# A change to a kernel

A Trainium2 kernel in raw Bass. Each change is traced through the code before it is run; then its result is given, and at the end why.

## The inputs

From the reference program:

~~~python
D_MODEL = 1024
BATCH = 1
SEQ = 256
DEPTH = 2
N_A_LAYERS = DEPTH // 2
N_B_LAYERS = DEPTH - N_A_LAYERS
N_META = 16
EPS = 1e-6
NEG_INF = -1e30
D_FF = 2816
GLA_HEADS = 4
GLA_DK = D_MODEL // 2 // GLA_HEADS
GLA_DV = D_MODEL // GLA_HEADS
GLA_QK = GLA_HEADS * GLA_DK
GLA_V = GLA_HEADS * GLA_DV
GLA_RANK = 16
GLA_TAU = 16.0
GLA_IN = 2 * GLA_QK + 2 * GLA_V + GLA_RANK
CHUNK = 64
N_Q_HEADS = 16
N_KV_HEADS = 4
HEAD_DIM = 64
GROUP = N_Q_HEADS // N_KV_HEADS
WINDOW = 128
ROT_DIM = HEAD_DIM // 4
ROPE_THETA = 500000.0
DEPTH_2 = 1
HG_HEADS = 4
HG_DK = 128
HG_DV = 128
HG_KEY_WIDTH = HG_HEADS * HG_DK
HG_WIDTH = HG_HEADS * HG_DV
HG_CHUNK = 64
MB_HEADS = 8
MB_DH = 64
MB_WIDTH = MB_HEADS * MB_DH
MB_BLOCK = 256
MB_TOPK = 3
MB_QCHUNK = 16
REL_BUCKETS = 32
REL_MAX_DIST = 128
N_GROUPS = 4
EXPERTS_PER_GROUP = 8
N_EXPERTS = N_GROUPS * EXPERTS_PER_GROUP
TOP_K = 2
EXPERT_HIDDEN = 512
MOE_BLOCK = 128
DN_ALPHA = (2.0 * DEPTH_2) ** 0.25
DN_BETA = (8.0 * DEPTH_2) ** -0.25
def setup_inputs(seed=0):
    out = dict(first_inputs(seed))
    for name, value in second_inputs(seed + 1).items():
        if name != "x":
            out[name + "_2"] = value
    return out
def setup_inputs(seed=0):
    import zlib
    import numpy as np
    out = dict(_drawn_inputs(seed))
    spreads = {}
    factors = {'gla_norm': 2.706,
     'kv_norm': 3.182,
     'swa_sinks': 8.0,
     'b_in_2': 8.0,
     'lb_logits_2': 7.995,
     'hg_norm_g_2': 3.565,
     'rel_bias_2': 3.22,
     'b_group_2': 38.335,
     'b_expert_2': 24.197,
     'ln2_b_2': 2.809}
    for name, (base, spread) in spreads.items():
        noise = np.random.default_rng([zlib.crc32(name.encode()), seed]).standard_normal(out[name].shape)
        drawn = base * np.exp(spread * noise) if base else spread * noise
        out[name] = __import__('jax').numpy.asarray(drawn.astype(out[name].dtype))
    for name, factor in factors.items():
        out[name] = (out[name] * factor).astype(out[name].dtype)
    return out
~~~

## The kernel

This version passes the check below. Parts that the changes do not touch are left out, as marked.

~~~python
from contextlib import ExitStack
import numpy as np
import concourse.bass as bass
from concourse import mybir
F32 = mybir.dt.float32
F32R = mybir.dt.float32r
I32 = mybir.dt.int32
U32 = mybir.dt.uint32
ALU = mybir.AluOpType
ACT = mybir.ActivationFunctionType
AX = mybir.AxisListType.X
P = 128
D = 1024
KT = D // P
SEQ = 256
META = 16
TA = SEQ + META
FF = 2816
FT = FF // P
EPS = 1e-6
LN_EPS = 1e-5
GH, GDK, GDV, CH = 4, 128, 256, 64
RANK = 16
NEG = -1e30
ALPHA = float(2.0 ** 0.25)
NE, EH = 32, 512
ARENA = 19008
SLOTS = 64
QUAD = 4 * SLOTS
MAXB = NE + 2 * SEQ // SLOTS
SWA_ROW = P + SEQ + 2 * META
MOBA_ROW = P + SEQ
RAW = 2
PARTS = 4
UNIT = 2 * KT * P
OUT_UNIT = FT * P
# ... lines 37 to 42 stand in the diff
                  ("swa0", P + META), ("swa1", SEQ + META), ("ninf", SEQ), ("onehot", 384)):
    C_COLS[_name] = (sum(n for _, n in C_COLS.values()), _n)
NC_COLS = sum(n for _, n in C_COLS.values())
LEVELS = [64, 32, 16, 8, 4, 2, 1, 0]
P_COLS = {}
for _name, _n in (("gains", 96), ("kv_norm", KT), ("b_gate", GH), ("gla_norm", 2), ("w_lr", KT * RANK),
                  ("w_gate", GH * GDK), ("b_in", 44), ("lb_logits", 8), ("hg_norm", 4), ("ln1_g", KT), ("ln1_b", KT),
                  ("w_route", KT * 36), ("b_route", 36), ("rel_bias", 8), ("sinks", 32)):
    P_COLS[_name] = (sum(n for _, n in P_COLS.values()), _n)
NP_COLS = sum(n for _, n in P_COLS.values())
def constants():
    c = {k: np.zeros((P, n), np.float32) for k, (_, n) in C_COLS.items()}
    i = np.arange(P)
    c["ident"][i, i] = 1
    c["ones"][:] = 1
    d = i % 64
    part = np.where(d < 8, i + 8, i - 8)
    m = i[d < 16]
    c["rot"][part[m], m] = 1
    s, t = i[:, None], i[None, :]
    c["pairmask"][:] = (s // CH == t // CH) & (s <= t)
    c["upper"][:] = s < t
    c["iota"][:] = np.arange(2 * SLOTS)
    col = np.arange(TA)
    c["reset_g"][:] = col % CH != 0
    c["reset_h"][:] = np.arange(SEQ) % P != 0
    inv = np.float32(500000.0) ** (-np.arange(0, 16, 2, dtype=np.float32) / np.float32(16))
    pos = np.where(col < SEQ, col + META, col - SEQ).astype(np.float32)
    ang = pos[None, :] * inv[d % 8][:, None]
    c["cos"][:] = np.where((d < 16)[:, None], np.cos(ang), 1)
    c["sin"][:] = np.where((d < 8)[:, None], -np.sin(ang), np.where((d < 16)[:, None], np.sin(ang), 0))
    own = np.where(t <= s, 0, NEG)
    c["swa0"][:, :P] = own
    c["swa1"][:, :P] = np.where(t > s, 0, NEG)
    c["swa1"][:, P:2 * P] = own
    c["ninf"][:, :] = np.where(np.arange(SEQ)[None, :] <= P + s, 0, NEG)
    dist = 255 - np.arange(384)
    dd = np.maximum(dist, 1).astype(np.float32)
    log_part = 16 + (np.log(dd / np.float32(16)) / np.float32(np.log(8.0)) * np.float32(16)).astype(np.int32)
    bucket = np.where(dist < 16, dist, np.minimum(log_part, 31))
    c["onehot"][:32] = (bucket[None, :] == np.arange(32)[:, None]) & (dist >= 0)[None, :]
    table = np.concatenate([c[k] for k in C_COLS], axis=1)
    levels = np.zeros((P, len(LEVELS), P), np.float32)
    for n, h in enumerate(LEVELS):
        if h:
            levels[:, n] = (s // (2 * h) == t // (2 * h)) & (s % (2 * h) < h) & (t % (2 * h) >= h)
        else:
            levels[:, n] = s == t
# ... lines 91 to 102 left out
    def at(self, i, it=0, body=0):
        b = self.banks[i % len(self.banks)]
        return b, self.base[b] + i // len(self.banks) + it * (body // len(self.banks))
def two_blocks(nc, xT, w_units, w_out_units, w_gate_up, w_down, table, levels, params, rows, out):
    ctx = ExitStack()
    with ctx:
        def sb(name, shape, dt=F32):
            return ctx.enter_context(nc.sbuf_tensor(name, shape, dt))
        def sem(name):
            return ctx.enter_context(nc.semaphore(name))
# ... lines 113 to 130 left out
        with before_moe as early:
            def eb(name, shape, dt=F32):
                return early.enter_context(nc.sbuf_tensor(name, shape, dt))
# ... lines 134 to 140 left out
        late = sb("late", [P, 3 * PIECE])
        m_low = sb("m_low", [P, 2 * D], F32R)
        moe = sb("moe", [P, RAW * OUT_UNIT + 2 * PARTS * HALF + ARENA - 7 * PIECE - 2 * D])
        soon = sb("soon", [P, 4 * PIECE])
        meta_i = sb("meta_i", [1, MAXB + 8], I32)
        ps = [ctx.enter_context(nc.psum_tensor(f"ps{b}", [P, 512], F32)) for b in range(8)]
        ln1_rows = nc.dram_tensor("ln1_rows", [1, 2 * D], F32, kind="Internal").ap()
        bias_rows = nc.dram_tensor("bias_rows", [8, P * 384], F32, kind="Internal").ap()
        def C(name, a=0, b=None, parts=slice(0, P)):
            at, n = C_COLS[name]
            return cst[parts, at + a:at + (n if b is None else b)]
        def W(name, a=0, b=None, parts=slice(0, P)):
            at, n = P_COLS[name]
            return par[parts, at + a:at + (n if b is None else b)]
        def gain(g, m, table=par):
            at = P_COLS["gains"][0] if table is par else 0
            return table[:, at + g * KT + m:at + g * KT + m + 1]
        place = [0]
        def room(n):
# ... lines 160 to 166 left out
        m_lg, m_lb = zg[:, 0:D], zg[:, D:2 * D]
# ... lines 168 to 183 left out
        g_v = room(2 * D)
        g_vm = room(D)
        g_r = zg
        g_b = room(GH * TA)
        g_att = g_b
        g_sq = room(2 * GH * TA)
        g_e1, g_e2 = g_sq[:, 0:GH * TA], g_sq[:, GH * TA:2 * GH * TA]
        g_o = room(KT * TA)
        g_e0, g_k = g_o[:, 0:GH * TA], g_o[:, GH * TA:2 * GH * TA]
        g_kw, g_q = room(GH * TA), room(GH * TA)
        g_kwT = room(GH * 384)
        g_s = room(GH * 4 * GDV)
        g_dec = room(GH * 4)
        g_lr = room(TA)
        place[0] = 0
        s_q = room(KT * SEQ)
        s_t = room(2 * SEQ)
        s_o = room(KT * SEQ)
        a_p = [room(2 * SWA_ROW) for _ in range(3)]
        a_pT = [room(1280) for _ in range(2)]
        place[0] = 0
        b_sga, b_sgb = zg, room(KT * SEQ)
        b_sg = room(4 * SEQ)
        b_p = room(8 * SEQ)
        b_kf, b_q = b_p[:, 0:4 * SEQ], b_p[:, 4 * SEQ:8 * SEQ]
        b_b, b_e, b_qk = (room(4 * SEQ) for _ in range(3))
        b_bo, b_sq = b_b, b_qk
        b_v, b_mv = room(2 * 512), room(2 * 512)
        b_mq, b_mk = room(4 * SEQ), room(4 * SEQ)
        b_bias = room(8 * SEQ)
        b_att = room(3 * 512)
        b_a = room(4 * SEQ)
        b_lv = room(len(LEVELS) * P)
        b_rows = room(2 * 512)
        b_pT = [arena[:, place[0] - 2 * 1024 + i * 768:place[0] - 2 * 1024 + (i + 1) * 768] for i in range(2)]
        b_ps = [b_p[:, 0:2 * MOBA_ROW], b_p[:, 2 * MOBA_ROW:4 * MOBA_ROW], b_att[:, 0:2 * MOBA_ROW]]
        place[0] = 0
        def moe_room(n):
            at = place[0]
            place[0] += n
            assert place[0] <= moe.shape[1], place[0]
            return moe[:, at:at + n]
        at = C_COLS["reset_g"][0]
        m_g, m_b = cst[:, at:at + D], cst[:, at + D:at + 2 * D]
        m_r = par
        r_, at_ = {}, 64
        for name, n in (("lg", 72), ("gl", 8), ("gt", 8), ("g1", 8), ("ge", 8), ("em", 64), ("tmp", 64), ("tmp2", 64), ("o1", 64),
                        ("o2", 64), ("gtop", 2), ("top1", 2), ("top2", 2), ("place", 2), ("ev", 2), ("pg", 2),
                        ("w1", 2), ("w2", 2), ("dest", 4), ("cnt", 32), ("nb", 32), ("end", 32), ("beg", 32),
                        ("eb", MAXB - NE), ("e64", 32), ("cmp", (MAXB - NE) * 32)):
            r_[name] = m_r[:, at_:at_ + n]
            at_ += n
        assert at_ <= NP_COLS, at_
        m_P = x_lo[:, 512:512 + 2 * QUAD]
        m_xT = moe_room(KT * QUAD)
        m_PW = moe_room(8 * P)
        m_t = [moe_room(QUAD) for _ in range(4)] + [kT[:, i, 0:QUAD] for i in range(2)]
        m_zero, m_alpha = moe_room(P), moe_room(P)
# ... lines 242 to 251 stand in the diff
        b_br = arena[:, 2 * FT * TA:2 * FT * TA + 8 * 384]
        consts_in, params_in, x_in, levels_in, rows_in, ln2_in = (
            sem(n) for n in ("consts_in", "params_in", "x_in", "levels_in", "rows_in", "ln2_in"))
        bias_out, bias_in, out_stored = sem("bias_out"), sem("bias_in"), sem("out_stored")
        full = [sem(f"full{b}") for b in range(8)]
# ... lines 257 to 264 stand in the diff
        sq_made, sq_used, std_made = sem("sq_made"), sem("sq_used"), sem("std_made")
        squared, sums_made = sem("squared"), sem("sums_made")
        eps_set, eps_made, turned_back = sem("eps_set"), sem("eps_made"), sem("turned_back")
        xhi_made, scaled = sem("xhi_made"), sem("scaled")
        gate_silu, hid_made = sem("gate_silu"), sem("hid_made")
        x_ready, h_ready = sem("x_ready"), sem("h_ready")
        act_chain, dve_chain = sem("act_chain"), sem("dve_chain")
        soft_made, decay_in, decay_made = (sem(n) for n in ("soft_made", "decay_in", "decay_made"))
        q_roped, neg_max, exp_made, p_ready = (sem(n) for n in ("q_roped", "neg_max", "exp_made", "p_ready"))
        lb_in, lb_exp = sem("lb_in"), sem("lb_exp")
        hg_arg, hg_ln, lvl_in, lvl_exp, lvl_ready = (
            sem(n) for n in ("hg_arg", "hg_ln", "lvl_in", "lvl_exp", "lvl_ready"))
        ln1_out, ln1_in, ln1_cols, stats_made, ln_std, x_scale, x2_gained, x2_ready = (
            sem(n) for n in ("ln1_out", "ln1_in", "ln1_cols", "stats_made", "ln_std", "x_scale", "x2_gained", "x2_ready"))
        route_in, route_exp, m_ready, table_ready = (
            sem(n) for n in ("route_in", "route_exp", "m_ready", "table_ready"))
        rows_lo, g_full, g_made = sem("rows_lo"), sem("g_full"), sem("g_made")
        p_made, pw_made, pw_turned, parts_made, moved = (
            sem(n) for n in ("p_made", "pw_made", "pw_turned", "parts_made", "moved"))
        y_ready, y_zeroed, silu_made, y_done = (sem(n) for n in ("y_ready", "y_zeroed", "silu_made", "y_done"))
        fin_var, fin_std, out_ready = (sem(n) for n in ("fin_var", "fin_std", "out_ready"))
        units, uses = Stream(), [0] * 8
        MAIN = [0, 1, 2, 3]
        G_INDEX = {0: 0, 1: 2, 2: 3, 3: 5}
        plan = {}
        def ffn_plan(n):
            plan[f"in{n}"] = (units.take(FT), Tiles(uses, MAIN, 2 * FT))
            plan[f"out{n}"] = (units.take(KT), Tiles(uses, MAIN, KT))
        def tiles(name, banks, n):
            plan[name] = Tiles(uses, banks, n)
        tiles("stat0", [7], 1)
        tiles("rconst", [6], 1)
        tiles("bias", [4, 5], 8)
        ffn_plan(0)
        tiles("stat1", [7], 1)
        tiles("stat2", [7], 1)
        tiles("lr", [4], 1)
        plan["r"] = (units.take(4), Tiles(uses, MAIN, 8))
        tiles("gate", [4, 5, 6, 7], 4)
        plan["v"] = (units.take(4), Tiles(uses, MAIN, 12))
        plan["k"] = (units.take(2), Tiles(uses, MAIN, 4))
        plan["q"] = (units.take(2), Tiles(uses, MAIN, 4))
        tiles("att", [0, 1, 2, 3], 4)
        tiles("kwT", [4, 5, 6, 7], 4)
        tiles("kv", list(range(8)), 12)
        tiles("o", list(range(8)), 8)
        tiles("gst", MAIN, 4)
        plan["gout"] = (units.take(4), Tiles(uses, MAIN, 8))
# ... lines 313 to 353 left out
        N_UNITS = units.n
# ... lines 355 to 357 left out
        def n_units_of(key):
            first = plan[key][0]
            return min([v[0] for v in plan.values() if isinstance(v, tuple) and v[0] > first] + [N_UNITS]) - first
        keys = [key for key, val in plan.items() if isinstance(val, tuple)]
        in_memory = [key for key in keys if key != "hi"]
        in_memory.insert(in_memory.index("mk") + 1, "hi")
        rows_at, next_row = {}, [0, 0]
        for key in in_memory:
            kind = int(key.startswith("out"))
            rows_at[key] = next_row[kind]
            next_row[kind] += n_units_of(key)
        runs = []
        for key in keys:
            kind, row, first, n = int(key.startswith("out")), rows_at[key], plan[key][0], n_units_of(key)
            last = runs[-1] if runs else None
            if last and last[0] == kind == 0 and last[2] + last[3] == first and last[1] + last[3] == row:
                runs[-1] = (0, last[1], last[2], last[3] + n)
            else:
                runs.append((kind, row, first, n))
        is_out = [False] * N_UNITS
        for kind, _, first, n in runs:
            for u in range(first, first + n):
                is_out[u] = bool(kind)
        def half_size(u):
            return HALF if is_out[u] else UNIT // 2
        def raw_slot(u, a, n):
            return raw[:, (u % RAW) * OUT_UNIT + a:(u % RAW) * OUT_UNIT + a + n]
        def part(w, c, a, n):
            return w[:, (c % PARTS) * HALF + a:(c % PARTS) * HALF + a + n]
        @block.sync
        def _(sp):
            sp.dma_start(h[:, :], xT).then_inc(x_in, 16)
            sp.dma_start(par[:, :], params).then_inc(params_in, 16)
            def load(kind, row, u, it=0):
                n = OUT_UNIT if kind else UNIT
                src = (w_out_units if kind else w_units)[bass.ds(row + RAW * it, 1), :, :]
                if not isinstance(it, int) or u >= RAW:
                    sp.wait_ge(lo_made, 2 * (u - RAW) + 2 + 2 * RAW * it)
                sp.dma_start(raw_slot(u, 0, n), src.rearrange("a p n -> (a p) n")).then_inc(landed[u % RAW], 16)
            last_units = plan["wo"][0]
            for kind, row, first, n in runs:
                head = RAW if first == 0 else 0
                tail = first + n - last_units if first <= last_units < first + n else 0
                for j in range(head):
                    load(kind, row + j, first + j)
                if head:
                    sp.dma_start(cst[:, :], table).then_inc(consts_in, 16)
                row, first, n = row + head, first + head, n - head - tail
                with sp.Fori(0, n // RAW) as it:
                    for j in range(RAW):
                        load(kind, row + j, first + j, it)
# ... lines 409 to 447 stand in the diff
        @block.gpsimd
        def _(pool):
            for i in (6, 7):
                pool.wait_ge(evac[plan["bias"].at(i)[0]], plan["bias"].at(i)[1] + 1)
            for i in range(8):
                pool.dma_start(bias_rows[i, :].rearrange("(p n) -> p n", p=P),
                               b_br[:, i * 384:(i + 1) * 384]).then_inc(bias_out, 16)
            pool.wait_ge(bias_out, 8 * 16)
            for i, name in enumerate(("ln1_g", "ln1_b")):
                at, n = P_COLS[name]
                with nc.allow_non_contiguous_dma(reason="two rows of gains"):
                    pool.dma_start(ln1_rows[0, i * D:(i + 1) * D].rearrange("(m p) -> p m", p=P),
                                   params[:, at:at + n]).then_inc(ln1_out, 16)
            pool.wait_ge(ln1_out, 32)
            for i in range(2):
                with nc.allow_non_contiguous_dma(reason="gains in the order of the gathered tiles"):
                    pool.dma_start(small[:, 272 + 8 * i:280 + 8 * i].rearrange("p (a k) -> p a k", k=4),
                                   ln1_rows[0, i * D:(i + 1) * D].rearrange("(a f k) -> f a k", a=2, k=4)).then_inc(ln1_cols, 16)
            t = plan["stat11"].at(0)
            pool.wait_ge(full[t[0]], t[1] + 1)
            for i in range(8):
                src = bias_rows[i, 127:127 + P * 383].rearrange("(p n) -> p n", p=P)[:, 0:SEQ]
                pool.dma_start(b_bias[:, i * SEQ:(i + 1) * SEQ], src).then_inc(bias_in, 16)
            pool.dma_start(b_lv, levels).then_inc(levels_in, 16)
            pool.dma_start(b_rows, rows[:, 0:1024]).then_inc(rows_in, 16)
            pool.wait_ge(x_ready, 12 * KT)
            pool.dma_start(zg[:, 0:2 * D], ln1_rows.to_broadcast([P, 2 * D])).then_inc(ln1_in, 16)
            t = plan["wo"][1].at(7)
            pool.wait_ge(full[t[0]], t[1] + 1)
            pool.dma_start(m_g, rows[:, 1024:2048]).then_inc(ln2_in, 16)
            pool.dma_start(m_b, rows[:, 2048:3072]).then_inc(ln2_in, 16)
            pool.wait_ge(ln1_in, 16)
            pool.wait_ge(silu_made, 1)
            pool.wait_ge(rows_lo, 4)
            for p in range(2):
                o = m_o[:, p * D:(p + 1) * D]
                nc.gpsimd.tensor_tensor(o, o, m_lg, ALU.mult).then_inc(x2_gained, 1)
                pool.wait_ge(x2_gained, p + 1)
                nc.gpsimd.tensor_tensor(o, o, m_lb, ALU.add).then_inc(x2_ready, 1)
        @block.tensor
        def _(pe):
            def mm(out_ap, lhsT, rhs, start, stop):
                return nc.tensor.matmul(out_ap, lhsT, rhs, start=start, stop=stop, skip_group_check=True)
            def turn(out_ap, in_ap):
                k = in_ap.shape[0]
                return nc.tensor.transpose(out_ap, in_ap, C("ident", 0, k, slice(0, k)))
            def free(t):
                if not isinstance(t[1], int) or t[1] > 0:
# ... lines 496 to 507 left out
            def project_as_made(u, T, i, src, w, x_base):
# ... lines 509 to 511 left out
                for k in range(KT):
                    x = slice(k * TA, k * TA + w)
                    pe.wait_ge(x_ready, x_base + k + 1)
                    for j in range(2):
                        first, m = three(banks[j][:, 0:w], part(w_hi, cs[j], k * P, P), part(w_lo, cs[j], k * P, P),
                                         src[0][:, x], src[1][:, x], k == 0, k == KT - 1)
# ... lines 518 to 521 left out
            def project(u, T, i, src, w, it=0, body=0, kt=KT, n_tiles=2, at=0, x_base=None, between=None, within=None):
                if x_base is not None and n_tiles == 2:
                    project_as_made(u, T, i, src, w, x_base)
                    return
                for j in range(n_tiles):
# ... lines 527 to 530 left out
                    for k in range(kt):
                        a = (j % (n_tiles // 2) * kt + k) * P
                        x = slice((at + k) * TA, (at + k) * TA + w)
                        if x_base is not None and j == 0:
                            pe.wait_ge(x_ready, x_base + k + 1)
                        if within is not None and (j, k) == (n_tiles - 1, kt - 2):
                            within()
                        first, m = three(bank[:, 0:w], part(w_hi, c, a, P), part(w_lo, c, a, P),
                                         src[0][:, x], src[1][:, x], k == 0, k == kt - 1)
# ... lines 540 to 542 left out
                    if j == 0 and between is not None:
                        between()
            def project_tokens(u, T, i, src, spans, between=None):
                for j, (a, n) in enumerate(spans):
                    t = T.at(i + j)
                    bank = free(t)
                    for k in range(KT):
# ... lines 550 to 552 left out
                        first, m = three(bank[0:n, 0:256], src[0][:, x], src[1][:, x],
# ... lines 554 to 558 left out
                    if j == 0 and between is not None:
# ... lines 560 to 565 left out
            def stat_end(n, w):
# ... lines 567 to 569 left out
                for _ in range(6):
# ... lines 571 to 584 left out
            def ffn(n, x_base, w, between=None):
# ... lines 586 to 588 left out
                with pe.Fori(1, FT // RAW) as it:
# ... lines 590 to 668 left out
            for i in range(GH):
# ... lines 670 to 672 left out
                v0, v1 = (g_v[:, t * D + i * GDV:t * D + (i + 1) * GDV] for t in (0, 1))
# ... lines 674 to 680 left out
            for i in range(GH):
                taken(plan["att"].at(i))
                taken(plan["kv"].at(3 * i + 2))
                for half in range(2):
# ... lines 685 to 688 left out
                    mm(bank[:, P:2 * P], g_v[:, D + c0:D + c0 + P], g_att[:, i * TA + P:i * TA + 2 * P], False, False)
# ... lines 690 to 730 left out
            def attend(names, groups, first, pbs, pTs, second, row, q_of, k_of, v_of, segs, turns, done, values=None):
                S, TT, V = (plan[x] for x in names)
                t_at = turned_at(turns)
                def scores(g):
                    done(g)
# ... lines 736 to 745 left out
                def turns_of(g):
                    for i, (rows, cols, parts) in enumerate(turns):
                        t = TT.at(len(turns) * g + i)
                        bank = free(t)
                        for u, s, c in parts:
                            n, b = divmod(u, 2)
# ... lines 752 to 757 left out
                def outputs(g):
                    t = V.at(g)
                    bank = free(t)
                    if g == 0 and values is not None:
# ... lines 762 to 772 left out
                if values is not None:
# ... lines 774 to 805 left out
            def section(name, js=None):
                u0, T = plan[name]
                for j in js if js is not None else range(4 if name in ("ga", "gb") else 2):
# ... lines 809 to 888 left out
                project(u0 + j, T, 2 * j, X, SEQ, x_base=None if j else 88,
                        between=(lambda: tokens_2(2)) if j == 3 else None)
                if 1 <= j < 3:
                    tokens_2(j - 1)
            tokens_2(3)
            pe.wait_ge(y_ready, 1)
            for i in range(4):
                taken(T.at((6, 7, 5)[i]) if i < 3 else t_route)
                m = mm(ps[i][:, :], m_zero, cst[:, 0:512], True, False)
            m.then_inc(y_zeroed, 1)
            for _ in range(4):
                mm(ps[0][:, :], m_zero, cst[:, 0:512], False, False)
            pe.wait_ge(m_ready, 1)
            t = plan["cnt"].at(0)
            bank = free(t)
            M0, M1 = m_r[:, 0:32], m_r[:, 32:64]
            mm(bank[:, 0:32], C("ones"), M0, True, False)
            mm(bank[:, 0:32], C("ones"), M1, False, True).then_inc(full[t[0]], 1)
            t = plan["pos"].at(0)
            bank = free(t)
            mm(bank[:, 0:32], C("upper"), M0, True, True)
            mm(bank[:, 32:64], C("upper"), M1, True, False)
            mm(bank[:, 32:64], C("ones"), M0, False, True)
            for p, left in enumerate(((("upper", M0),), (("upper", M1), ("ones", M0)))):
                at = slice(64 + 32 * p, 96 + 32 * p)
                for i, (name, M) in enumerate(left):
                    mm(bank[:, at], C(name), M, i == 0, False)
                m = mm(bank[:, at], C("iota", SLOTS, SLOTS + 1, slice(0, 1)).to_broadcast([1, P]), C("iota", 0, 32, slice(0, 1)),
                       False, True)
            m.then_inc(full[t[0]], 1)
            for _ in range(3):
                mm(ps[0][:, :], m_zero, cst[:, 0:512], False, False)
            def gather(q, n):
                bank = ps[GATHER[q]]
                if q == 3:
                    pe.wait_ge(g_made, 4 * n + 1)
                for j in range(2):
                    kt = 2 * q + j
                    for p in range(2):
                        for x in (m_xhi, m_xlo):
                            m = mm(bank[:, j * QUAD:(j + 1) * QUAD], x[p][:, kt * P:(kt + 1) * P],
                                   m_P[:, p * QUAD:(p + 1) * QUAD], p == 0 and x is m_xhi, p == 1 and x is m_xlo)
                m.then_inc(g_full, 1)
            def combine(s, ps_of=(0, 1)):
                for p in ps_of:
                    for n in range(2):
                        hs = slice(64 * n, 64 * n + 64)
                        for y in m_y:
# ... lines 937 to 953 stand in the diff
                        for j in range(2):
# ... lines 955 to 961 stand in the diff
                pe.wait_ge(pw_made, b + 1)
                for p in range(2):
                    m = turn(ps[7][:, p * P:(p + 1) * P], m_PW[:, (2 * s + p) * P:(2 * s + p + 1) * P])
                m.then_inc(pw_turned, 1)
                combine(s - 1, (0,))
                pe.wait_ge(evac[5], E_BASE[5] + b + 1)
                for c in range(2):
                    m = turn(ps[6][:, c * P:(c + 1) * P], m_h[:, c * P:(c + 1) * P])
                m.then_inc(full[6], 1)
                combine(s - 1, (1,))
                if s == 3:
                    pe.wait_ge(p_made, quad + 2)
                    gather(0, quad + 1)
                    gather(1, quad + 1)
                pe.wait_ge(ht_made, b + 1)
                if s == 3:
# ... lines 978 to 992 stand in the diff
            for i in (4, 5, 6):
                pe.wait_ge(evac[i], E_BASE[i])
            for q in range(4):
                pe.wait_ge(rows_lo, 2 if q < 2 else 4)
                gather(q, 0)
            pe.wait_ge(y_ready, 2)
            for s in range(4):
                expert(0, s)
                if s >= 2:
                    p = s - 2
                    pe.wait_ge(x2_ready, p + 1)
                    for n in range(2):
                        mm(ps[2 * p + n][:, :], m_alpha, m_o[:, p * D + n * 512:p * D + (n + 1) * 512], False, False)
            pe.wait_ge(count_ready, 1)
            n_quads = pe.value_load(meta_i[0:1, MAXB:MAXB + 1], min_val=NE // 4, max_val=MAXB // 4)
            with pe.Fori(1, n_quads) as quad:
                for s in range(4):
                    expert(quad, s)
            pe.wait_ge(evac[7], E_BASE[7] + 4 * n_quads)
            for p in range(2):
                combine(3, (p,)).then_inc(y_done, 1)
        @block.scalar
        def _(act):
            chain, ahead = [0], [0]
            def did(ins):
                ins.then_inc(act_chain, 1)
                chain[0] += 1
            def own():
                act.wait_ge(act_chain, chain[0])
            def filled(t):
                act.wait_ge(full[t[0]], t[1] + 1)
                return ps[t[0]]
            def split_half(u, j, it=0, filled_since=False):
                n = half_size(u)
                c = 2 * u + j
                act.wait_ge(landed[u % RAW], 16 * (u // RAW + 1) + 16 * it)
                if (not isinstance(it, int) or c >= PARTS) and not filled_since:
                    act.wait_ge(half_begun, c - PARTS + 2 + 2 * RAW * it)
                nc.scalar.activation(part(w_hi, c, 0, n), raw_slot(u, j * n, n), ACT.Copy).then_inc(hi_made, 1)
            def split(u, it=0):
                split_half(u, 0, it)
                split_half(u, 1, it)
            def split_to(u, halves=2):
                while ahead[0] < min(2 * u + halves, 2 * N_UNITS):
                    split_half(ahead[0] // 2, ahead[0] % 2)
                    ahead[0] += 1
            def square(q, src, w):
                if q % 8 >= 2:
                    act.wait_ge(sq_used, 7 * (q // 8) + q % 8 - 1)
                nc.scalar.activation(sq[:, q % 2, 0:w], src, ACT.Square).then_inc(sq_made, 1)
            def high(m, src, w, dst=x_hi, **scale):
                nc.scalar.activation(tile(dst, m, w), src, ACT.Copy, **scale).then_inc(xhi_made, 1)
            def operands(n, w, gain_of, also=None):
                for m in range(KT):
                    if n:
                        act.wait_ge(h_ready, 8 * (n // 2 - 1) + m + 1)
                    if also is not None:
# ... lines 1050 to 1058 left out
                if n:
                    nc.scalar.activation(sq[:, 0, 0:w], var[:, 0:w], ACT.Square,
                                         scale=float((EPS * D / P) ** 0.5)).then_inc(eps_made, 1)
                if also is not None:
                    for m in range(KT):
                        high(m, tile(h, m, w), w, scale=gain_of(m))
            def root(t, src, dst):
                act.wait_ge(evac[t[0]], t[1] + 1)
                nc.scalar.activation(dst, src, ACT.Sqrt).then_inc(std_made, 1)
            def root_stat(n, w, columns=False):
# ... lines 1069 to 1072 left out
                if columns:
                    nc.scalar.activation(small[:, 252:254], bank[:, 300:302], ACT.Sqrt, scale=1.0 / D)
                    nc.scalar.activation(small[0:META, 254:255], bank[0:META, 302:303], ACT.Sqrt, scale=1.0 / D)
                if n % 2 or n == 0:
                    nc.scalar.activation((var if n else std)[:, 0:w], bank[:, 0:w], ACT.Sqrt, bias=small[:, 264:265],
                                         scale=1.0 / D).then_inc(evac[t[0]], 1)
                else:
                    nc.scalar.activation(std[:, 0:w], bank[:, 0:w], ACT.Sqrt, scale=1.0 / D).then_inc(evac[t[0]], 1)
            def branch_out(name, n, g, table, w, per=2):
# ... lines 1082 to 1094 left out
                if u < N_UNITS:
                    split_half(u, 1, filled_since=True)
                    ahead[0] += 1
            def ffn(n, g, w):
# ... lines 1099 to 1106 left out
                with act.Fori(1, FT // 2 - 1) as it:
# ... lines 1108 to 1194 left out
            def attend(names, groups, first, pbs, pTs, second, row, turns, o, sinks, between=None):
                S, TT, V = (plan[x] for x in names)
                def exponents(g):
# ... lines 1198 to 1201 left out
                    for u in range(4):
                        n, b = divmod(u, 2)
# ... lines 1204 to 1212 left out
                if between is not None:
                    between(0)
                for g in range(groups):
                    if g + 1 < groups:
                        exponents(g + 1)
                    if g == 0 and between is not None:
# ... lines 1219 to 1241 left out
            def sect(name, i, dst, func, col):
                t = plan[name][1].at(i)
                split_to(plan[name][0] + i // 2 + 1)
                nc.scalar.activation(dst, filled(t)[:, 0:SEQ], func, bias=b_in(col)).then_inc(evac[t[0]], 1)
# ... lines 1246 to 1257 left out
            for j in range(8):
                for i in range(2):
                    name, m = ("ga", 2 * j + i) if j < 4 else ("gb", 2 * (j - 4) + i)
                    dst = tile(b_sga, m, SEQ) if j < 4 else b_sgb[:, m * SEQ:(m + 1) * SEQ]
                    sect(name, m, dst, ACT.Sigmoid, (28 if j < 4 else 36) + m)
# ... lines 1263 to 1284 left out
            split_to(N_UNITS)
# ... lines 1286 to 1290 left out
            for i in (0, 2, 1, 3):
                t = plan["xtok"].at(i)
                p, c = i // 2, i % 2 * 512
                a = p * D + c
# ... lines 1295 to 1314 left out
            act.wait_ge(count_ready, 1)
            n_quads = act.value_load(meta_i[0:1, MAXB:MAXB + 1], min_val=NE // 4, max_val=MAXB // 4)
            with act.Fori(0, n_quads) as quad:
                for s in range(4):
                    b = 4 * quad + s
# ... lines 1320 to 1325 left out
                    if s == 3:
                        for q in range(4):
                            gathered(q, quad + 1)
# ... lines 1329 to 1333 left out
            for p in range(2):
                act.wait_ge(out_ready, 2 * p + 2)
                act.dma_start(out[0, p * P:(p + 1) * P, 512:D], m_o[:, p * D + 512:(p + 1) * D]).then_inc(out_stored, 16)
            act.wait_ge(out_stored, 64)
        @block.vector
        def _(dve):
# ... lines 1340 to 1345 left out
            def own(c=None):
                dve.wait_ge(dve_chain, chain[0] if c is None else c)
# ... lines 1348 to 1364 left out
            def split_to(u, halves=2):
                while ahead[0] < min(2 * u + halves, 2 * N_UNITS):
                    split_half(ahead[0] // 2, ahead[0] % 2)
                    ahead[0] += 1
            def low_part(dst, src):
                return v.tensor_tensor(dst[1], src, dst[0].bitcast(F32), ALU.subtract)
            def to_x(m, src, w):
                dst = tile(x_hi, m, w), tile(x_lo, m, w)
                then(v.tensor_copy(dst[0], src))
                low_part(dst, src).then_inc(x_ready, 1)
# ... lines 1375 to 1382 left out
            def inverse_root(t, w, mean_of, eps, mid, root, dst):
# ... lines 1384 to 1387 left out
                then(v.reciprocal(dst, root))
# ... lines 1389 to 1398 left out
            def low(m, w, factor=None, dst=(x_hi, x_lo), src=None):
                highs[0] += 1
                dve.wait_ge(xhi_made, highs[0])
                src = tile(h, m, w) if src is None else src
                hi = tile(dst[0], m, w).bitcast(F32)
                if factor is None:
                    e = v.tensor_tensor(tile(dst[1], m, w), src, hi, ALU.subtract)
                else:
                    e = v.scalar_tensor_tensor(tile(dst[1], m, w), src, factor, hi, ALU.mult, ALU.subtract)
# ... lines 1408 to 1422 left out
            def residual(name, n, w, factor_of=None, dst=(x_hi, x_lo), per=2):
# ... lines 1424 to 1439 left out
                for m in range(KT + 2):
# ... lines 1441 to 1450 left out
                    if m >= 2:
                        low(m - 2, w, factor_of and factor_of(m - 2), dst)
                split_to(u0 + (KT - 1) // per + 2)
            def ffn_in(n, w):
                u0, T = plan[f"in{n}"]
                def hidden(j, it):
                    tg, tu = T.at(2 * j, it, 4), T.at(2 * j + 1, it, 4)
                    at = it * (2 * TA) + j * TA
                    cols = slice(at, at + w) if isinstance(it, int) else bass.ds(at, w)
# ... lines 1460 to 1473 left out
                with dve.Fori(1, FT // 2 - 1) as it:
# ... lines 1475 to 1546 left out
            for j in range(4):
                split_to(plan["v"][0] + j + 1)
                for s, n in enumerate((P, P, META)):
                    t = plan["v"][1].at(3 * j + s)
                    dst = g_vm[0:n, j * 256:(j + 1) * 256] if s == 2 else g_v[:, s * D + j * 256:s * D + (j + 1) * 256]
                    v.tensor_scalar(dst, filled(t)[0:n, 0:256], small[0:n, 256 + s:257 + s], None, ALU.mult)\
# ... lines 1553 to 1606 left out
            for i in range(GH):
# ... lines 1608 to 1611 left out
                for half in range(2):
                    o = tile(g_o, 2 * i + half, TA)
                    v.tensor_tensor(o, o, r, ALU.mult).then_inc(scaled, 1)
                    if i or half:
                        low(2 * i + half - 1, TA, src=tile(g_o, 2 * i + half - 1, TA))
            low(7, TA, src=tile(g_o, 7, TA))
# ... lines 1618 to 1668 left out
            def attend(names, groups, first, pbs, second, row, masks_of, sinks, between=None, values=None):
# ... lines 1670 to 1692 left out
                def normalise(g):
# ... lines 1694 to 1699 left out
                    for u in range(4):
                        n, b = divmod(u, 2)
# ... lines 1702 to 1704 left out
                for g in range(2):
                    maxima(g)
                    if values is not None:
                        values(g)
                normalise(0)
                for g in range(groups):
# ... lines 1711 to 1714 left out
                    if between is not None:
# ... lines 1716 to 1783 left out
            def token_rows(name, dst, at, j):
                for p in range(2):
                    t = plan[name][1].at(2 * j + p)
                    v.tensor_tensor(dst[:, p * 512 + j * 256:p * 512 + (j + 1) * 256], filled(t)[:, 0:256],
# ... lines 1788 to 1914 left out
            def rows_low(half):
                for p in range(2):
                    mine(plan["xtok"].at(2 * p + half))
                    c = half * 512
                    a = p * D + c
# ... lines 1920 to 1983 left out
            v.tensor_copy(meta_i[0:1, MAXB:MAXB + 1], r_["place"][0:1, 0:1]).then_inc(count_ready, 1)
# ... lines 1985 to 2010 left out
            dve.wait_ge(count_ready, 1)
            n_quads = dve.value_load(meta_i[0:1, MAXB:MAXB + 1], min_val=NE // 4, max_val=MAXB // 4)
            with dve.Fori(0, n_quads) as quad:
                for s in range(4):
                    b = 4 * quad + s
                    if s == 0:
                        dve.wait_ge(moved, quad + 1)
                        dve.wait_ge(pw_made, b + 4)
                        choose().then_inc(parts_made, 1)
                        dve.wait_ge(parts_made, 2 * quad + 3)
                        dve.wait_ge(g_full, 4 * quad + 4)
# ... lines 2022 to 2029 left out
                    if s == 0:
                        dve.wait_ge(parts_made, 2 * quad + 4)
                        dve.wait_ge(p_made, quad + 2)
# ... lines 2033 to 2050 left out
            for p in range(2):
                for n in range(2):
                    did(v.scalar_tensor_tensor(m_o[:, p * D + n * 512:p * D + (n + 1) * 512], ps[2 * p + n][:, :],
# ... lines 2054 to 2057 left out
                for n in range(2):
                    o = m_o[:, p * D + n * 512:p * D + (n + 1) * 512]
                    v.scalar_tensor_tensor(o, o, small[:, 106 + p:107 + p], m_b[:, n * 512:(n + 1) * 512], ALU.mult, ALU.add)\
                        .then_inc(out_ready, 1)
def kernel(x, meta_tokens, norm_gains, w_ffn_in, w_ffn_out, gla_w_in, gla_w_gate, gla_b_gate, gla_norm, gla_w_out,
# ... lines 2063 to 2077 left out
    def ffn_in(w):
        return by_feature(np.stack([w[:, :FF].reshape(D, FT, P), w[:, FF:].reshape(D, FT, P)], axis=2).reshape(D, 2 * FF))
# ... lines 2080 to 2102 left out
    par = {k: np.zeros((P, n), f) for k, (_, n) in P_COLS.items()}
# ... lines 2104 to 2118 left out
    heads = [t * 8 + half * 4 + i for t in range(2) for i in range(4) for _ in range(2) for half in range(2)]
# ... lines 2120 to 2129 left out
    out = nc.dram_tensor("out", (1, SEQ, D), F32, kind="ExternalOutput").ap()
# ... lines 2131 to 2133 left out
~~~

## The check

Each version is built for the chip and then run in the instruction-level simulator with its race detector on. The run must end, and the outputs must be finite and agree with the reference within bounds. A version can fail by a data race, a semaphore race, a deadlock, NaN or inf, wrong values, a read of memory that it has not written, or a refusal by the build. The simulator fills memory that was never written with NaN and refuses most reads of bytes that still belong to an earlier tile. The race detector takes semaphore waits and drains, with what follows from them, as order. Queue order serves between TensorE's matmuls and transposes, except in the row-tile case below; on another engine it does not order a compute instruction's write after an earlier compute instruction's read, whatever the distance. It also counts as data races, when nothing orders them, two engines on one PSUM bank and 32-partition quadrant, reads included; two matmuls from different row tiles of one tiling mode into one bank and quadrant; and two Pool instructions in which different Q7 cores both read or both write the same 16 partitions, the cores being counted from each operand's start partition. A wait on an engine's compute instruction covers its earlier compute instructions. Most reads of SBUF or PSUM bytes last written under another tensor's name are refused, padding included.

## Change 1, to the kernel above

~~~diff
--- before.py
+++ after.py
@@ -37,6 +37,7 @@
 HALF = OUT_UNIT // 2
 EXP_UNITS = 3
 PIECE = 2 * UNIT
+PIECE_PARTS = 2
 C_COLS = {}
 for _name, _n in (("ident", P), ("ones", P), ("rot", P), ("pairmask", P), ("upper", P), ("iota", 2 * SLOTS),
                   ("reset_g", TA), ("reset_h", SEQ), ("cos", TA), ("sin", TA),
@@ -242,10 +243,9 @@
         m_w = moe_room(4)
         m_xhi, m_xlo = [x_hi[:, 768:768 + D], x_lo[:, 1024:1024 + D]], [m_low[:, 0:D], m_low[:, D:2 * D]]
         m_iota = sq[:, 0, 0:QUAD]
-        piece_ahead = soon[:, 0:PIECE]
-        pieces = {at: (late if early is None else soon)[:, n * PIECE:(n + 1) * PIECE]
-                  for at, early, n in (((0, 1), True, 1), ((0, 2), True, 2), ((1, 0), True, 3),
-                                       ((1, 1), None, 0), ((1, 2), None, 1), ((0, 0), None, 2))}
+        piece_rooms = [soon[:, n * PIECE:(n + 1) * PIECE] for n in range(4)] + [late[:, n * PIECE:(n + 1) * PIECE] for n in range(3)]
+        N_ROOMS = len(piece_rooms)
+        loop_rooms = [(4 * EXP_UNITS + n) % N_ROOMS if n < 2 else n - 1 for n in range(2 * EXP_UNITS)]
         m_h, m_sg, m_hT = vs[:, 0, :], vs[:, 1, :], vs[:, 2, :]
         m_y, m_pT = (x_hi[:, 0:512], x_lo[:, 0:512]), [x_hi[:, 512:512 + 2 * P], x_hi[:, 1792:1792 + 2 * P]]
         m_o = h[:, 0:2 * D]
@@ -257,8 +257,8 @@
         evac = [sem(f"evac{b}") for b in range(8)]
         landed = [sem(f"landed{s}") for s in range(RAW)]
         hi_made, lo_made, hw_made = sem("hi_made"), sem("lo_made"), sem("hw_made")
-        e_landed = [sem(f"e_landed{s}") for s in range(2 * EXP_UNITS)]
-        ahead_landed, count_ready = sem("ahead_landed"), sem("count_ready")
+        e_landed = [[sem(f"e_landed{s}_{g}") for g in range(PIECE_PARTS)] for s in range(2 * EXP_UNITS + 1)]
+        count_ready = sem("count_ready")
         half_begun = sem("half_begun")
         exp_begun = sem("exp_begun")
         ht_made, w_taken, yhi_made = sem("ht_made"), sem("w_taken"), sem("yhi_made")
@@ -409,39 +409,43 @@
                 for j in range(n // RAW * RAW, n):
                     load(kind, row + j, first + j)
                 last_row = row + n
-            def load_piece(e, i, dst, done):
+            def load_piece(e, i, room, begun=None):
                 src = w_gate_up[bass.ds(e, 1), 4 * P * i:4 * P * (i + 1), :] if i < 2 else w_down[bass.ds(e, 1), :, :]
-                sp.dma_start(dst, src.rearrange("a (p k) n -> p (a k n)", k=4)).then_inc(done, 16)
-            def load_expert(e, slot, begun=None, of=range(EXP_UNITS)):
-                for i in of:
+                src = src.rearrange("a (p k) n -> p a k n", k=4)
+                n = 4 // PIECE_PARTS
+                for g in range(PIECE_PARTS):
                     if begun is not None:
-                        sp.wait_ge(exp_begun, begun + i + 2)
-                    load_piece(e, i, pieces[slot, i], e_landed[slot * EXP_UNITS + i])
-            def first_loads(j):
+                        sp.wait_ge(exp_begun, begun + g)
+                    sp.dma_start(piece_rooms[room][:, g * n * D:(g + 1) * n * D].rearrange("p (a k n) -> p a k n", a=1, k=n),
+                                 src[:, :, g * n:(g + 1) * n, :]).then_inc(e_landed[room][g], 16)
+            def load_ahead(piece):
+                load_piece(piece // EXP_UNITS, piece % EXP_UNITS, piece % N_ROOMS)
+            for j in range(N_UNITS - last_units):
+                load(0, last_row + j, last_units + j)
                 if j == 0:
                     sp.wait_ge(x_ready, 11 * KT)
-                    load_piece(0, 0, piece_ahead, ahead_landed)
-                elif j < 3:
-                    load_expert(0, 0, of=(j,))
-                else:
-                    load_expert(1, 1, of=(0,))
-            for j in range(N_UNITS - last_units):
-                load(0, last_row + j, last_units + j)
-                first_loads(j)
+                load_ahead(j)
             sp.wait_ge(lo_made, 2 * N_UNITS)
-            load_expert(1, 1, of=(1,))
+            load_ahead(4)
             t = plan["wo"][1].at(7)
             sp.wait_ge(full[t[0]], t[1] + 1)
-            load_expert(1, 1, of=(2,))
-            load_expert(2, 0, of=(0,))
-            load_expert(2, 0, 0, of=(1, 2))
-            load_expert(3, 1, EXP_UNITS)
+            load_ahead(5)
+            load_ahead(6)
+            for piece in range(7, 6 * EXP_UNITS):
+                e, i = divmod(piece, EXP_UNITS)
+                if e < 4:
+                    load_piece(e, i, piece % N_ROOMS, PIECE_PARTS * (piece - 7) + 2)
+                else:
+                    n = piece % (2 * EXP_UNITS)
+                    load_piece(e, i, loop_rooms[n], PIECE_PARTS * (piece - (7 if e == 4 and n < 2 else 6)) + 2)
             sp.wait_ge(table_ready, 1)
             n_pairs = sp.value_load(meta_i[0:1, MAXB + 1:MAXB + 2], min_val=NE // 2, max_val=MAXB // 2)
-            with sp.Fori(2, n_pairs) as pair:
+            with sp.Fori(3, n_pairs) as pair:
                 for j in range(2):
                     e = sp.value_load(meta_i[0:1, bass.ds(2 * pair + j, 1)], min_val=0, max_val=NE - 1)
-                    load_expert(e, j, 2 * EXP_UNITS * pair + EXP_UNITS * (j - 2))
+                    for i in range(EXP_UNITS):
+                        n = j * EXP_UNITS + i
+                        load_piece(e, i, loop_rooms[n], PIECE_PARTS * 2 * EXP_UNITS * pair + PIECE_PARTS * (n - 6) + 2)
             for p in range(2):
                 sp.wait_ge(out_ready, 2 * p + 1)
                 sp.dma_start(out[0, p * P:(p + 1) * P, 0:512], m_o[:, p * D:p * D + 512]).then_inc(out_stored, 16)
@@ -937,17 +941,20 @@
                             m = mm(ps[2 * p + n][:, :], m_pT[s % 2][hs, p * P:(p + 1) * P], y[hs, :], False, False)
                 return m
             def expert(quad, s):
-                b, r = 4 * quad + s, s % 2
-                use = 32 * quad + 16 * (s // 2) + 16
+                b = 4 * quad + s
+                def arrived(i, g):
+                    piece = EXP_UNITS * s + i
+                    if isinstance(quad, int):
+                        room, use = piece % N_ROOMS, 16 * (piece // N_ROOMS + 1)
+                    else:
+                        room, use = loop_rooms[piece % 6], 32 * quad + 16 * (s // 2) + 16
+                    pe.wait_ge(e_landed[room][g], use)
+                    return piece_rooms[room]
                 pe.wait_ge(evac[5], E_BASE[5] + b)
                 for i in range(2):
-                    weights = pieces[r, i]
-                    if isinstance(b, int) and b == i == 0:
-                        weights = piece_ahead
-                        pe.wait_ge(ahead_landed, 16)
-                    else:
-                        pe.wait_ge(e_landed[r * EXP_UNITS + i], use - 16 if r == i == 0 else use)
                     for kk in range(4):
+                        if kk % (4 // PIECE_PARTS) == 0:
+                            weights = arrived(i, kk * PIECE_PARTS // 4)
                         k = 4 * i + kk
                         if s == 0 and k in (0, 4, 6):
                             pe.wait_ge(g_made, 4 * quad + max(2, k // 2 + 1))
@@ -955,7 +962,7 @@
                             wt = weights[:, kk * D:(kk + 1) * D].rearrange("p (g f j k) -> p g j f k", g=2, j=2, k=2)[:, :, j]
                             m = mm(ps[5][64 * j:64 * j + 64, :].rearrange("p (g f k) -> p g f k", g=2, k=2),
                                    m_xT[:, k * QUAD + s * 64:k * QUAD + s * 64 + 64], wt, k == 0, k == KT - 1)
-                            if kk == 0 and j == 0:
+                            if kk % (4 // PIECE_PARTS) == 0 and j == 0:
                                 m.then_inc(exp_begun, 1)
                 m.then_inc(full[5], 1)
                 pe.wait_ge(evac[7], E_BASE[7] + b)
@@ -978,15 +985,16 @@
                     gather(2, quad + 1)
                     gather(3, quad + 1)
                 pe.wait_ge(w_taken, b + 1)
-                pe.wait_ge(e_landed[r * EXP_UNITS + 2], use)
                 for i in range(2):
+                    if 2 * i % (4 // PIECE_PARTS) == 0:
+                        weights = arrived(2, 2 * i * PIECE_PARTS // 4)
                     for kk in range(2):
                         k = 2 * i + kk
                         for n in range(2):
                             a = k * D + n * 512
                             m = mm(ps[7][64 * n:64 * n + 64, :], m_hT[:, kk * P + 64 * i:kk * P + 64 * i + 64],
-                                   pieces[r, 2][:, a:a + 512], k == 0, k == 3)
-                            if k == 0 and n == 0:
+                                   weights[:, a:a + 512], k == 0, k == 3)
+                            if k % (4 // PIECE_PARTS) == 0 and n == 0:
                                 m.then_inc(exp_begun, 1)
                 m.then_inc(full[7], 1)
             pe.wait_ge(p_made, 1)
~~~

### Trace

1. The hunks, in order.
- Constants: adds `PIECE_PARTS = 2`.
- Buffers: `piece_ahead` and `pieces` become `piece_rooms`, with rooms 0..3 in `soon` and 4..6 in `late`. `N_ROOMS` is 7, and a list `loop_rooms` is added.
- Semaphores: six `e_landed` plus `ahead_landed` become 7 x 2 `e_landed[room][g]`.
- SP: each piece is loaded as two DMAs. Pieces 0..6 go ahead, 7..17 are static, and the dynamic loop starts at pair 3.
- PE gate/up matmuls (bank 5): `arrived(i, g)` picks room and count. `exp_begun` rises twice per piece.
- PE down matmuls (bank 7): likewise, two waits and two increments.

2. Sizes and slices. `UNIT` is 2*8*128 = 2048 and `PIECE` is 4096 = 4*D. `soon` holds 4 pieces and `late` 3, so the seven rooms fit exactly and no SBUF is added. With `n = 4 // PIECE_PARTS` = 2, part g covers columns g*2048 to g*2048+2048 of a room. The destination view is [128, 1, 2, 1024]. The source `src[:, :, g * n:(g + 1) * n, :]` is also [128, 1, 2, 1024], with 1024 contiguous elements last. Row 4p+k lands at column k*D, where `weights[:, kk * D:(kk + 1) * D]` reads it. Dim 0 alone walks partitions. Seven more semaphores are created; the printed names come to far fewer than 256. Layout closes.

3. Do the first loads arrive before their regions are free? Formerly `piece_ahead` was `soon` piece 0, loaded at j=0 after `x_ready` 88, and j=1,2,3 filled `soon` 1, 2, 3. Now `load_ahead(j)` fills rooms 0..3 at the same points, with the same wait kept before j=0. The old (1,1) in `late` 0 came after `lo_made`; so does `load_ahead(4)`, room 4. The old (1,2) and next (0,0), in `late` 1 and 2, came after `plan["wo"]` tile 7; so do pieces 5 and 6, in rooms 5 and 6. Each region is first written behind the same wait as before. The `wo` section's four 256-column steps match j = 0..3.

4. `exp_begun` arithmetic. In gate/up the increment sits on kk = 0 and 2 with j = 0; in down on k = 0 and 2 with n = 0. That is two per piece and six per expert. Part g of piece q starts at count 2q+g+1. A reload of part g needs the following part begun, count 2q+g+2. `load_piece` waits for `begun + g` with begun = 2q+2, which is exactly that. A wait on a matmul's increment covers earlier matmuls, and the Trainium skill's TensorE page states that MATMULs complete in program order. So the read-before-overwrite order holds if q is the true previous occupant.

5. Previous occupants, static part. Pieces 7..11 use rooms 0..4, whose occupants are 0..4, and begun is 2(piece-7)+2. Correct. `loop_rooms`: n=0 gives 12 % 7 = 5, n=1 gives 6, and n=2..5 give 1, 2, 3, 4. So the list is [5, 6, 1, 2, 3, 4].
- Piece 12 (e=4, n=0) goes to room 5, occupant 5, and the code subtracts 7. Correct.
- Piece 13 goes to room 6, occupant 6, subtract 7. Correct.
- Pieces 14, 15, 16, 17 go to rooms 1, 2, 3, 4, occupants 8, 9, 10, 11, subtract 6. Correct.

6. Dynamic part. For pair 3 and n=0, piece 18 goes to room 5 with occupant 12. The wait is 12*3 + 2*(0-6) + 2 = 26 = 2*12+2. A middle trip, pair 8 n=3, is piece 51 with occupant 45: 96 - 6 + 2 = 92 = 2*45+2. Correct. Every expert has one base block: `eb` is only MAXB-NE = 8 wide, and the earlier code already loaded block 0..3 experts statically. The lines filling the first `meta_i` entries are left out, so experts 4 and 5 for blocks 4 and 5 rest on that layout.

7. Do PE's arrival counts agree? For quad 0 the branch is `use = 16 * (piece // N_ROOMS + 1)`: pieces 0..6 wait 16, and pieces 7..11 wait 32. Both match one and two DMAs on each `e_landed[room][g]`.

8. Register branch, quad 1, s=0: `room, use = loop_rooms[piece % 6], 32 * quad + 16 * (s // 2) + 16`.
- i=2, piece 14: room 1, use 48. Room 1 has received pieces 1, 8, 14, giving 48. Agrees.
- s=1, piece 15: room 2, pieces 2, 9, 15, giving 48. Piece 17: room 4, pieces 4, 11, 17, giving 48. Agree.
- i=0, piece 12: room 5, use 48. Room 5 has received piece 5 (16) and piece 12 (32). The third arrival is piece 18. The wait asks for 48 where 32 is available.
- i=1, piece 13: room 6, pieces 6 and 13, giving 32 against 48. Same mismatch.

9. Can the missing 16 come anyway? The only writer of `e_landed[5][0]` is `load_piece` with room 5. SP must issue piece 18 part 0, which waits `exp_begun` >= 26. PE reaches block 4 having made 4 experts * 6 = 24 increments. Its next increment is on the first matmul of piece 12, after `pe.wait_ge(e_landed[5][0], 48)`. PE waits for piece 18, and SP waits for two increments PE has not made. No other engine raises `exp_begun` in the printed lines.

10. Is the loop entered? `n_quads` has `min_val=NE // 4` = 8, so `pe.Fori(1, n_quads)` runs. Inside, `quad` is not an int, so the second branch is taken. The removed code had the matching exception, `use - 16 if r == i == 0 else use`, for a room filled one time fewer. The new rooms 5 and 6 need such an allowance and have none.

11. Anything met earlier? In quad 0 the two parts have separate semaphores, each with one DMA in flight at a time, since a reload follows PE's wait and matmuls on the previous load. Part g is `kk * PIECE_PARTS // 4`, giving 0 at kk=0 and 1 at kk=2; in down it is i. `weights` is set at i=0 before use. Rooms are read only after their count. No race or unwritten read precedes block 4.

12. Forecast: layout, reload waits and quad 0 hold. At block 4 PE waits for 48 on a semaphore that stands at 32, and the SP load that would raise it depends on PE's later matmuls. The cycle occurs on every schedule, so the version ends in a deadlock.

Verdict before the run: it deadlocks (chance of passing: 3 in 100).

### Result

The version deadlocked.

~~~text
DeadlockException: Deadlock detected!
simulate(): machine quiescent with 8 timeline(s) still parked — deadlock:
  Core 0: SP waits for PE, PE waits for SP.
  The program has branches, so an instruction said to be still to come may never run.
  Core 0: SP is stuck at I-475 (DMACopy, kernel.py:419): exp_begun (Sem146) is 24 and must be >= 25. PE I-8250 (Matmult, kernel.py:494) would add 1, but comes 1 instruction after I-8248, where PE is stuck; 23 more instructions would add to it.
  Core 0: PE is stuck at I-8248 (RegisterAlu, just before kernel.py:494): e_landed5_0 (Sem140) is 32 and must be >= 48. SP I-515 (DMACopy, kernel.py:419) would add 16, but comes 12 instructions after I-475, where SP is stuck.
  Core 0: ACT is stuck at I-10156 (RegisterAlu, just before kernel.py:1330): full5 (Sem114) is 37 and must be >= 38. PE I-8274 (Matmult, kernel.py:494) would add 1, but comes 18 instructions after I-8248, where PE is stuck; 3 more instructions would add to it.
  Core 0: PL is stuck at I-12822 (EventSemaphore, just after kernel.py:490): barrier_Pool_Activation_PE_DVE_SP_gather (Sem96) is 0 and must be >= 4. SP I-12819 (Drain, just after kernel.py:451) would add 1, but comes 54 instructions after I-475, where SP is stuck; 3 more instructions would add to it.
  Core 0: DVE is stuck at I-12714 (TensorTensor, kernel.py:2033): silu_made (Sem202) is 4 and must be >= 5. ACT I-10158 (Activation, kernel.py:1330) adds 1 on each pas
~~~

## Trying a fix

Steps 8 to 10 found this fault: rooms 5 and 6 are filled once fewer. PE needs `e_landed5_0` >= 48 with 32 landed, piece 12's data; SP needs `exp_begun` >= 25 with 24, at part 1 of piece 17, ahead of piece 18. The `use` line must ask 16 less there.

~~~diff
--- before.py
+++ after.py
@@ -948,5 +948,5 @@
                         room, use = piece % N_ROOMS, 16 * (piece // N_ROOMS + 1)
                     else:
-                        room, use = loop_rooms[piece % 6], 32 * quad + 16 * (s // 2) + 16
+                        room, use = loop_rooms[piece % 6], 32 * quad + 16 * (s // 2) + (0 if piece % 6 < 2 else 16)
                     pe.wait_ge(e_landed[room][g], use)
                     return piece_rooms[room]
~~~

Piece 12 now waits for 32 and piece 18 for 48, its second and third arrivals in room 5; room 6 is alike. Rooms 1 to 4 keep their right counts. Each later load waits for a matmul behind PE's wait, so no increment races with it. The remaining risk is a left-out line, such as the `meta_i` layout behind experts 4 and 5, or a fault in the loop that never ran. A pass is very likely. Chance of passing: 93 in 100.

The patched version passed the check.

The run confirms that the corrected count closes the cycle and that the later trips end with right values in the simulator; the patched version was not run on a chip. The patch cures the fault and gives up no overlap and no part of the change. Room 6 is mended by the same line, and no other printed place needs it. In the forecast, "the loop that never ran" fits only SP's loop: PE had entered `pe.Fori(1, n_quads)`.

## Why change 1 failed

The rule comes from the code and the message: a wait must not count a load that is issued only after the waiter has moved on. Before the change, `use - 16 if r == i == 0 else use` protected the one slot that was filled once fewer. A chip has the same two waits and would hang; the Trainium skill's page on debugging hangs lists unsatisfiable semaphore waits as a cause. The chip case is not run.

The trace in hindsight. The forecast of the trace was right. Steps 8 and 9 decided it.

Step 9 is false in "SP waits for two increments PE has not made": SP is parked earlier, at 25, on piece 17 part 1, one increment short. The wait for 26 belongs to piece 18, which it never reaches. The cycle is the same.

The result confirms that quad 0 makes all 24 of its increments, and that the register branch is entered. Step 6 rested on left-out lines for the first `meta_i` entries; the patched version speaks for that layout in the simulator.

To carry over. When the buffers of a loop may have been filled unequally often before it starts, as where seven rooms are filled in turn and the loop then cycles through six of them, count the loads each buffer has received at the first trip of the register-indexed loop, buffer by buffer, and compare each with its wait. A special case that the old code made for one slot, such as `use - 16 if r == i == 0 else use`, points to the buffers to count first.
